# A change to a kernel

A Trainium2 kernel in raw Bass. Each change is traced through the code before it is run; then its result is given, and at the end why.

## The inputs

From the reference program:

~~~python
D_MODEL = 1024
BATCH = 1
SEQ = 1024
DEPTH = 1
CHUNK = 64
PLE_DIM = 256
EPS = 1e-6
LRU_WIDTH = D_MODEL // 2
LRU_BLOCKS = 8
LRU_BLOCK = LRU_WIDTH // LRU_BLOCKS
CONV_WIDTH = 4
LRU_C = 8.0
N_Q_HEADS = 8
N_KV_HEADS = 2
HEAD_DIM = 64
Q_GROUP = N_Q_HEADS // N_KV_HEADS
WINDOW = 128
WINDOW_CHUNKS = WINDOW // CHUNK
ATTN_WIDTH = N_Q_HEADS * HEAD_DIM
KV_WIDTH = N_KV_HEADS * HEAD_DIM
MIX_WIDTH = LRU_WIDTH + ATTN_WIDTH
IN_WIDTH = 2 * LRU_WIDTH + ATTN_WIDTH + 2 * KV_WIDTH
D_FF = 4 * D_MODEL
NEG_INF = -1e30
kernel_name = "hymba_rglru_swa_sink_alibi_block"
_drawn_inputs = setup_inputs
def setup_inputs(seed: int = 0) -> dict:
    key = jax.random.key(seed)
    ks = jax.random.split(key, 24)
    f32 = jnp.float32
    def nrm(k, shape, scale):
        return jax.random.normal(k, shape, f32) * scale
    def gain(k, shape):
        return 1.0 + 0.05 * jax.random.normal(k, shape, f32)
    a0 = jax.random.uniform(ks[10], (DEPTH, LRU_WIDTH), f32, 0.9, 0.999)
    base = a0 ** (1.0 / LRU_C)
    lam = jnp.log(base) - jnp.log1p(-base)
    return {
        "x": nrm(ks[0], (BATCH, SEQ, D_MODEL), 1.0),
        "p": nrm(ks[1], (DEPTH, BATCH, SEQ, PLE_DIM), 1.0),
        "g_mix": gain(ks[2], (DEPTH, D_MODEL)),
        "w_in": nrm(ks[3], (DEPTH, D_MODEL, IN_WIDTH), D_MODEL ** -0.5),
        "w_conv": nrm(ks[4], (DEPTH, CONV_WIDTH, LRU_WIDTH), CONV_WIDTH ** -0.5),
        "b_conv": nrm(ks[5], (DEPTH, LRU_WIDTH), 0.02),
        "w_lru_a": nrm(ks[6], (DEPTH, LRU_BLOCKS, LRU_BLOCK, LRU_BLOCK), LRU_BLOCK ** -0.5),
        "b_lru_a": nrm(ks[7], (DEPTH, LRU_WIDTH), 0.02),
        "w_lru_i": nrm(ks[8], (DEPTH, LRU_BLOCKS, LRU_BLOCK, LRU_BLOCK), LRU_BLOCK ** -0.5),
        "b_lru_i": nrm(ks[9], (DEPTH, LRU_WIDTH), 0.02),
        "lru_lambda": lam,
        "sinks": nrm(ks[11], (DEPTH, N_Q_HEADS), 0.5),
        "g_lru_out": gain(ks[12], (DEPTH, LRU_WIDTH)),
        "g_attn_out": gain(ks[13], (DEPTH, ATTN_WIDTH)),
        "w_out": nrm(ks[14], (DEPTH, MIX_WIDTH, D_MODEL), MIX_WIDTH ** -0.5),
        "g_ffn": gain(ks[15], (DEPTH, D_MODEL)),
        "w_ff1": nrm(ks[16], (DEPTH, D_MODEL, D_FF), D_MODEL ** -0.5),
        "w_ff2": nrm(ks[17], (DEPTH, D_FF, D_MODEL), D_FF ** -0.5),
        "g_ple": gain(ks[18], (DEPTH, D_MODEL)),
        "w_ple_gate": nrm(ks[19], (DEPTH, D_MODEL, D_MODEL), D_MODEL ** -0.5),
        "w_ple_proj": nrm(ks[20], (DEPTH, PLE_DIM, D_MODEL), PLE_DIM ** -0.5),
        "g_final": gain(ks[21], (D_MODEL,)),
    }
def setup_inputs(seed=0):
    import zlib
    import numpy as np
    out = dict(_drawn_inputs(seed))
    spreads = {}
    factors = {'b_lru_a': 21.369, 'b_lru_i': 8.0, 'g_ple': 25.929}
    for name, (base, spread) in spreads.items():
        noise = np.random.default_rng([zlib.crc32(name.encode()), seed]).standard_normal(out[name].shape)
        drawn = base * np.exp(spread * noise) if base else spread * noise
        out[name] = __import__('jax').numpy.asarray(drawn.astype(out[name].dtype))
    for name, factor in factors.items():
        out[name] = (out[name] * factor).astype(out[name].dtype)
    return out
~~~

## The kernel

This version passes the check below. Parts that the changes do not touch are left out, as marked.

~~~python
from contextlib import ExitStack
import numpy as np
import concourse.bass as bass
from concourse import mybir
F32 = mybir.dt.float32
F32R = mybir.dt.float32r
ALU = mybir.AluOpType
ACT = mybir.ActivationFunctionType
AX = mybir.AxisListType
P = 128
SEQ = 1024
D = 1024
KD = D // P
HALF = SEQ // 2
# ... lines 15 to 37 left out
PARTS = ((0, HALF), (HALF, HALF // 2), (HALF + HALF // 2, HALF // 2))
LAST = len(PARTS) - 1
# ... lines 40 to 57 left out
GATE_TOKENS = (PARTS[0], (HALF, HALF), PARTS[1], PARTS[2])
# ... lines 59 to 63 left out
POOL_OUT, DVE_OUT = (6, 7), range(6)
LAST_HALVES = PARTS[LAST][1] // P
# ... lines 66 to 76 left out
def build(nc, x, p, vectors, gates_w, w_in, w_out, w_ff1, w_ff2, w_ple_gate, w_ple_proj, alibi, out):
    ctx = ExitStack()
    with ctx:
# ... lines 80 to 85 left out
        XT, HH, HL, WH, WL, ST = 0, 32 * KB, 64 * KB, 96 * KB, 112 * KB, 128 * KB
        T, Y, G, Q = 144 * KB, 160 * KB, 176 * KB, 192 * KB
        KV = 208 * KB
        xT = at("xT", XT, [P, KD, SEQ])
# ... lines 90 to 136 left out
        r_fin = at("r_fin", KV, [P, SEQ])
# ... lines 138 to 145 left out
        for name, shape in (("r_mix", [P, SEQ]), ("ident", [P, P]), ("ones", [P, P]), ("vec", [P, NVEC]),
# ... lines 147 to 153 left out
        r_mix, ident, ones, vec = (small[n] for n in ("r_mix", "ident", "ones", "vec"))
# ... lines 155 to 158 left out
        (v_mix, v_conv, v_bconv, v_ba, v_bi, v_lam, v_lru, v_att, v_ffn, v_ple, v_fin, sink) = (
            vec[:, VEC[n]] for n in VEC)
        c_tanh, c_exp = lam[:, 4, :], lam[:, 5, :]
        bank = [ctx.enter_context(nc.psum_tensor(f"bank{i}", [P, HALF], F32)) for i in range(8)]
        x_in = [sem(f"x_in{i}") for i in range(8)]
        stage_in = [sem(f"stage_in{i}") for i in range(STAGES)]
        vec_in, gatew_in, bias_in, p_in = sem("vec_in"), sem("gatew_in"), sem("bias_in"), sem("p_in")
# ... lines 166 to 170 left out
        out_ready = [sem(f"out_ready{k}") for k in range(KD)]
# ... lines 172 to 199 left out
        fin_diagonal, fin_spread, fin_kept = (sem(n) for n in ("fin_diagonal", "fin_spread", "fin_kept"))
# ... lines 201 to 203 left out
        def half(hf):
            return slice(hf * HALF, (hf + 1) * HALF)
# ... lines 206 to 240 left out
        def main_bank(g):
            if g < L0:
                if g < 8:
                    return bank[g], None
                return bank[g % IN_BANKS], g - 8 if g < 12 else g - IN_BANKS
            if g < A0:
                i = (g - L0) % OUT_BANKS
                if g - L0 < OUT_BANKS:
                    return bank[i], max(q for q in range(L0) if q % IN_BANKS == i)
                return bank[i], g - OUT_BANKS
            i = A_BANKS[(g - A0) % 4]
            if g - A0 < 4:
                return bank[i], max(q for q in range(L0, A0) if (q - L0) % OUT_BANKS == i) if i < OUT_BANKS else None
            return bank[i], g - 4
        def in_group(g):
            if g < 8:
                return (g % 4) // 2, g // 4, g % 2
            return g // 4, (g % 4) // 2, g % 2
        def gate_block(i, n):
            m = n ^ i
            return slice(m * HD, (m + 1) * HD)
        def place(s):
            return (s % 2, s // 2) if s < 4 else (s // 2, s % 2)
        def piece_free(eng, n):
            if n < 2:
                eng.wait_ge(main_done, 6 + 2 * n)
            elif n < IN_PIECES:
                eng.wait_ge(main_done, 4 * (n + 1))
            elif n < IN_PIECES + 2:
                eng.wait_ge(main_done, L0 + 8 * (n - IN_PIECES + 1))
            else:
                eng.wait_ge(main_done, A0 + 12 + 4 * (n - IN_PIECES - 2))
        def tokens(part):
            return slice(PARTS[part][0], sum(PARTS[part]))
        def span(n):
            return (half(n % 2), HALF) if n < SS_FIN else (tokens(n - SS_FIN), PARTS[n - SS_FIN][1])
        def ring_tile(ring, q):
            return ring[:, q % RING, :] if q < SQ_BY[SS_FIN] else ring[:, q % RING, 0:PARTS[LAST][1]]
        def result(k, part):
            return xT[:, k, tokens(part)]
        def cell(q):
            m, t = CELLS[q]
# ... lines 283 to 292 stand in the diff
            first = tokens(LAST).start + c * P
            return r_fin[:, first:first + P]
        def cell_square(q):
            return sq2[:, (SQ_BY[SS_FIN - 1] + q) % RING, 0:cell(q)[3]]
        def add_square(eng, n, i, ring, total):
            q = SQ_BY[n] - SQ_TILES[n] + i
            if n >= 2 and i == 0:
                eng.wait_ge(ss_done, n - 1)
            eng.wait_ge(sq_done, q + 1)
            if q >= 1:
                eng.wait_ge(sq_used, q)
            dst, src = total[:, span(n)[0]], ring_tile(ring, q)
            if i == 0:
                eng.tensor_copy(dst, src).then_inc(sq_used, 1)
            else:
                eng.tensor_tensor(dst, dst, src, ALU.add).then_inc(sq_used, 1)
        block = ctx.enter_context(nc.Block())
        @block.sync
        def _(sp):
            def load_x(i):
                hf, k = i // 4, 2 * (i % 4)
                sp.dma_start(xT[:, k:k + 2, half(hf)], x.rearrange("(k p) t -> p k t", p=P)[:, k:k + 2, half(hf)]
                             ).then_inc(x_in[i], 16)
            def load_half(s, src):
                if s >= STAGES:
                    sp.wait_ge(w_split, s - STAGES + 1)
                sp.dma_start(stage[:, s % STAGES, :], src).then_inc(stage_in[s % STAGES], 16)
            def load_piece(n, w, i):
# ... lines 321 to 327 stand in the diff
                    x_in[1] if k == 2 else third_x_in, 16)
            for s in range(1, 4):
                if s > 1:
                    load_x(s)
                load_half(s, w_in[place(s)])
            for i in range(4, 8):
                load_x(i)
            for n in range(2, IN_PIECES):
                load_piece(n, w_in, n)
                if n == 2:
                    sp.dma_start(gate_w[:, :, :, :], gates_w).then_inc(gatew_in, 16)
            load_piece(IN_PIECES, w_out, 0)
            sp.wait_ge(y_normed, LT)
            sp.dma_start(bias[:, :], alibi).then_inc(bias_in, 16)
            for i in range(1, OUT_PIECES):
                load_piece(IN_PIECES + i, w_out, i)
            load_piece(FF_FIRST, w_ff1, 0)
            load_piece(FF_FIRST + 1, w_ff2, 0)
            def load_w1(b):
                for h in range(2):
                    sp.dma_start(w_raw[:, FF_FIRST % 2, h * HP:(h + 1) * HP], w_ff1[b, h]).then_inc(w1_in, 16)
            def load_w2(b):
                sp.wait_ge(ff2_done, 16 * b)
                for h in range(2):
                    sp.dma_start(w_raw[:, (FF_FIRST + 1) % 2, h * HP:(h + 1) * HP], w_ff2[b, h]).then_inc(w2_in, 16)
            sp.wait_ge(ff1_done, 4)
            load_w1(1)
            load_w2(1)
            with sp.Fori(2, FF_BLOCKS) as b:
                sp.wait_ge(prod_done, PRODUCTS * b - PRODUCTS)
                load_w1(b)
                load_w2(b)
            sp.wait_ge(prod_done, PRODUCTS * (FF_BLOCKS - 2) + 3)
            sp.dma_start(pT[:, :, :], p.rearrange("(k q) t -> q k t", q=P)).then_inc(p_in, 16)
            for h in range(2):
                sp.dma_start(pw_raw[:, h * HP:(h + 1) * HP], w_ple_proj[0, h]).then_inc(pw_in, 16)
            sp.wait_ge(prod_done, PRODUCTS * (FF_BLOCKS - 2) + 5)
            for i in range(GATE_PIECES):
                load_half(2 * (GATE_FIRST + i), w_ple_gate[i, 0])
                if i == 0:
                    sp.wait_ge(u_scaled, 4 * (FF_BLOCKS - 1))
                load_half(2 * (GATE_FIRST + i) + 1, w_ple_gate[i, 1])
            out_tiles = out.rearrange("(k p) t -> p k t", p=P)
            for part in range(LAST):
                for pair in range(KD // 2):
                    k = 2 * pair
                    sp.wait_ge(out_ready[k], part + 1)
                    sp.wait_ge(out_ready[k + 1], part + 1)
                    sp.dma_start(out_tiles[:, k:k + 2, tokens(part)], result(slice(k, k + 2), part)
                                 ).then_inc(out_done[pair], 16)
            for run in SP_STORES:
                for k in range(run.start, run.stop):
                    sp.wait_ge(out_ready[k], LAST + 1)
                sp.dma_start(out_tiles[:, run, tokens(LAST)], result(run, LAST)).then_inc(last_done, 16)
            for pair in range(KD // 2):
                sp.wait_ge(out_done[pair], 16 * LAST)
            sp.wait_ge(last_done, 16 * (len(SP_STORES) + len(ACT_STORES)))
        @block.gpsimd
        def _(pool):
            pool.memset(ident[:, :], 0.0).then_inc(pool_chain, 1)
            pool.memset(ones[:, :], 1.0).then_inc(consts, 1)
# ... lines 389 to 444 left out
            def w2_low(b):
                for h in range(2):
                    o = slice(h * HP, (h + 1) * HP)
                    pool.wait_ge(w2_high, 2 * b + (h - 1))
                    pool.tensor_tensor(w_lo[:, (FF_FIRST + 1) % 2, o], w_raw[:, (FF_FIRST + 1) % 2, o],
                                       w_hi[:, (FF_FIRST + 1) % 2, o], ALU.subtract).then_inc(w2_split, 1)
            pool.wait_ge(w_split, 2 * FF_FIRST + 3)
            low(2 * FF_FIRST + 3)
            pool.wait_ge(w_split, 2 * FF_FIRST + 4)
            pool.wait_ge(u_sq, RING_FREE + 3)
            pool.wait_ge(u_high, RING_FREE + 3)
            pool.tensor_tensor(u_lo[:, 0, half(1)], usq[:, 0, :], u_hi[:, 0, half(1)], ALU.subtract).then_inc(u_ready, 1)
            w1_low(1)
            pool.wait_ge(t_ready[3], LT)
            w2_low(1)
            w1_low(2)
            with pool.Fori(2, FF_BLOCKS - 1) as b:
                w2_low(b)
                w1_low(b + 1)
            w2_low(FF_BLOCKS - 1)
            sums(SS_PLE, sq2, acc2)
            low(2 * GATE_FIRST)
            low(2 * GATE_FIRST + 1)
            total_rest(pool, SS_PLE)
            low(2 * (GATE_FIRST + 1))
            low(2 * (GATE_FIRST + 1) + 1)
            sums(SS_PLE + 1, sq2, acc2)
            total_rest(pool, SS_PLE + 1)
            def final_add(q):
                m, t, tok, _ = cell(q)
                if m == 0:
                    pool.wait_ge(ss_done, SS_PLE + t + 1)
                pool.wait_ge(sq_done, SQ_BY[SS_FIN - 1] + q + 1)
                pool.wait_ge(sq_used, SQ_BY[SS_FIN - 1] + q)
                dst = acc2[:, tok]
                if m == 0:
                    pool.tensor_copy(dst, cell_square(q)).then_inc(sq_used, 1)
                else:
                    pool.tensor_tensor(dst, dst, cell_square(q), ALU.add).then_inc(sq_used, 1)
            for q in range(len(CELLS) - 2):
                final_add(q)
            pool.wait_ge(x_scaled, KD)
            pool.wait_ge(fin_kept, 1)
            for k in POOL_OUT:
                pool.tensor_tensor(result(k, LAST), xT[:, k, tokens(LAST)], r_fin[:, tokens(LAST)], ALU.mult
                                   ).then_inc(out_ready[k], 1)
        @block.tensor
        def _(pe):
            def passes(o, whi, wlo, hh, hl, first, last, onto=False):
                pe.matmul(o, whi, hh, start=first, stop=False, skip_group_check=onto)
                pe.matmul(o, whi, hl, start=False, stop=False, skip_group_check=onto)
                return pe.matmul(o, wlo, hh, start=False, stop=last, skip_group_check=onto)
            def group(g, n, kt, m, hf, k_h, h_first, ready, middle=None):
                cols = PIECE // kt
                o, before = main_bank(g)
                o = o[:, :]
                if before is not None:
                    pe.wait_ge(main_free, before + 1)
                for k in range(kt):
                    if ready and k == 0:
                        pe.wait_ge(w_split, 2 * n + 1)
                    if ready and k == kt // 2:
                        pe.wait_ge(w_split, 2 * n + 2)
                    if h_first is not None:
                        pe.wait_ge(h_ready, h_first + k + 1)
                    if middle is not None and k == kt // 2:
                        middle()
                    c = k * cols + m * P
                    sl = [w[:, n % 2, c:c + P] for w in (w_hi, w_lo)]
                    hh, hl = h_hi[:, k_h + k, half(hf)], h_lo[:, k_h + k, half(hf)]
                    last = passes(o, sl[0], sl[1], hh, hl, k == 0, k == kt - 1)
                last.then_inc(main_done, 1)
            def first_half():
                pe.wait_ge(first_high, 1)
                pe.wait_ge(h_high, H_MIX + 1)
                for m in range(2):
                    pe.matmul(bank[m][:, :], w_hi[:, 0, m * P:(m + 1) * P], h_hi[:, 0, half(0)], start=True,
                              stop=False)
                pe.wait_ge(first_low, 1)
                for m in range(2):
                    pe.matmul(bank[m][:, :], w_lo[:, 0, m * P:(m + 1) * P], h_hi[:, 0, half(0)], start=False,
                              stop=False)
                pe.wait_ge(h_ready, H_MIX + 1)
                for m in range(2):
                    pe.matmul(bank[m][:, :], w_hi[:, 0, m * P:(m + 1) * P], h_lo[:, 0, half(0)], start=False,
                              stop=False)
                for s in range(4):
                    n, h = place(s)
# ... lines 533 to 545 left out
            def sum_rows(n, total, b):
                if n >= 1:
                    pe.wait_ge(rms_done, n)
                tok, width = span(n)
                if n in SPLIT_SUMS:
# ... lines 551 to 553 left out
                    pe.matmul(bank[b][:, 0:width], ones_r[:, :], hi, start=True, stop=False)
                    pe.matmul(bank[b][:, 0:width], ones_r[:, :], lo, start=False, stop=True).then_inc(ss_done, 1)
                else:
                    pe.wait_ge(sq_used, SQ_BY[n])
                    pe.matmul(bank[b][:, 0:width], ones[:, :], total[:, tok], start=True, stop=True
# ... lines 559 to 628 left out
            for _ in range(WARM):
                pe.matmul(bank[7][:, 0:P], ones[:, :], ones[:, :], start=True, stop=True)
# ... lines 631 to 672 left out
            n1, n2 = FF_FIRST % 2, (FF_FIRST + 1) % 2
            def product(b, i):
                o = bank[(0, 1, 3, 2, 3, 0, 2)[i]][:, :]
                if i == 4:
                    pe.wait_ge(p5_read, b)
                if i == 5:
                    pe.wait_ge(p1_read, b)
                if i == 6:
                    pe.wait_ge(u3_made, b)
                pe.wait_ge(w1_split, PRODUCTS * b + (i + 1 - PRODUCTS))
                whi, wlo = left(i, w_hi, s_hi), left(i, w_lo, s_lo)
                hh, hl = right(i, h_hi, t_hi), right(i, h_lo, t_lo)
                for k in range(LT):
                    last = passes(o, whi[:, k, :], wlo[:, k, :], hh[:, k, :], hl[:, k, :], i < 4 and k == 0, k == LT - 1,
                                  i >= 4)
                last.then_inc(prod_done, 1)
            def ff2(b):
                for hf in range(2):
                    pe.wait_ge(u_ready, 4 * b + (2 * hf + 2 + RING_FREE))
                    for m in range(KD):
                        q = KD * hf + m
                        o = bank[4 + q % 4][:, :]
                        pe.wait_ge(y_added, 16 * b + (q + 1))
                        for k in range(2):
                            c = k * D + m * P
                            hh, hl = u_hi[:, k, half(hf)], u_lo[:, k, half(hf)]
                            last = passes(o, w_hi[:, n2, c:c + P], w_lo[:, n2, c:c + P], hh, hl, k == 0, k == 1)
                        last.then_inc(ff2_done, 1)
            pe.sem_inc(relu_done, 4)
            pe.sem_inc(y_added, 4)
            pe.wait_ge(rms_done, SS_ATT + 2)
            pe.wait_ge(w_split, 2 * (FF_FIRST + 1))
            for hf in range(2):
                for m in range(2):
                    pe.wait_ge(relu_done, 2 * hf + m + 1)
                pe.wait_ge(main_free, A0 + (14, 16)[hf])
                for k, m in [(k, m) for k in range(KD) for m in range(2)]:
                    if m == 0:
                        pe.wait_ge(ffn_ready, KD * hf + k + 1)
                    c = k * 256 + m * P
                    last = passes(bank[FIRST_FF[2 * hf + m]][:, :], w_hi[:, n1, c:c + P], w_lo[:, n1, c:c + P],
# ... lines 714 to 720 stand in the diff
            ff2(0)
            pe.wait_ge(relu_done, 4 + 4)
            for i in range(PRODUCTS):
                if i in (1, 2, 3, 6):
                    pe.wait_ge(t_ready[(0, 2, 1, 3, 0, 0, 4)[i]], LT)
                product(1, i)
            pe.wait_ge(w2_split, 2)
            ff2(1)
            with pe.Fori(2, FF_BLOCKS) as b:
                for i in range(PRODUCTS):
                    if i < 4:
                        pe.wait_ge((c11_read, u2_made, c12_made, c21_made)[i], b - 1)
                    product(b, i)
                pe.wait_ge(w2_split, 2 * b)
                ff2(b)
            pe.wait_ge(c11_read, FF_BLOCKS - 1)
            pe.wait_ge(u2_made, FF_BLOCKS - 1)
            pe.wait_ge(c12_made, FF_BLOCKS - 1)
            pe.wait_ge(c21_made, FF_BLOCKS - 1)
            def gate(q, middle=None):
                m, t, tok, width = cell(q)
                n = GATE_FIRST + m // 2
                if q >= 4:
                    pe.wait_ge(gate_scaled, q - 3)
                elif q < 2:
                    pe.wait_ge(pp_kept, 4 + q + 1)
                o = bank[GATE_BANKS[q % 4]][:, 0:width]
                for k in range(KD):
                    if m % 2 == 0 and k % 4 == 0:
                        pe.wait_ge(w_split, 2 * n + 1 + k // 4)
                    if m == 0:
                        pe.wait_ge(h_ready, H_PLE + KD * t + k + 1)
                    if middle is not None and k == 1:
                        middle()
                    c = k * 256 + (m % 2) * P
                    last = passes(o, w_hi[:, slot(n), c:c + P], w_lo[:, slot(n), c:c + P],
                                  h_hi[:, k, tok], h_lo[:, k, tok], k == 0, k == KD - 1)
                last.then_inc(gate_done, 1)
            def project(j, m, tok, width):
                if j == 0:
                    pe.wait_ge(pw_ready, 2)
# ... lines 762 to 765 left out
                    if j >= 4:
                        pe.wait_ge(pp_kept, j - 3)
                else:
                    o = bank[2 + j % 2]
                    if j < KD + 2:
                        pe.wait_ge(pp_kept, j - 1)
                    else:
                        pe.wait_ge(x_gated, 2 * CELLS.index(LATE_CELLS[j - KD - 2]) + 1)
                for k in range(2):
                    c = k * D + m * P
                    last = passes(o[:, 0:width], pw_hi[:, c:c + P], pw_lo[:, c:c + P],
                                  pT_hi[:, k, tok], pT_lo[:, k, tok], k == 0, k == 1)
                last.then_inc(ple_done, 1)
            for m in range(KD):
                project(m, m, half(0), HALF)
            pe.wait_ge(y_added, 4 + 16 * FF_BLOCKS)
            sum_rows(SS_PLE, acc2, 4)
            for q in range(0, len(CELLS), 2):
                gate(q)
                gate(q + 1, (lambda: sum_rows(SS_FIN + 1, acc2, 4)) if q == 16 else None)
                for i in (q, q + 1):
                    m, t, tok, width = cell(i)
                    if t > 0:
                        project(KD + LATE_CELLS.index(CELLS[i]), m, tok, width)
                if q == 2:
                    sum_rows(SS_PLE + 1, acc2, 4)
                if q == 12:
                    sum_rows(SS_FIN, acc2, 4)
            n = SS_FIN + LAST
            tok, width = span(n)
            pe.wait_ge(gate_scaled, len(CELLS) - 1)
            pe.wait_ge(sq_used, SQ_BY[n] - 2)
            pe.wait_ge(rms_done, n)
            def column_sums(c, src, first, last):
                return pe.matmul(bank[FIN_BANKS[c]][:, 0:1], src[:, c * P:(c + 1) * P], ones[:, 0:1], start=first, stop=last)
            for _ in range(WARM_END):
                pe.matmul(bank[5][:, 0:P], ones[:, :], ones[:, :], start=True, stop=True)
            for c in range(LAST_HALVES):
                column_sums(c, acc2[:, tok], True, False)
            pe.wait_ge(sq_done, SQ_BY[n] - 1)
            for c in range(LAST_HALVES):
                column_sums(c, ring_tile(sq2, SQ_BY[n] - 2), False, False)
# ... lines 808 to 817 stand in the diff
                n, h = place(s)
                act.wait_ge(stage_in[s % STAGES], stage_count(s))
                o = h * HP
                hi = w_hi[:, slot(n), o:o + HP]
                act.activation(hi, stage[:, s % STAGES, :], ACT.Copy).then_inc(w_high, 1)
            def stage_count(s):
                return 16 * (s // STAGES + 1)
            def split_high(i, src, scale, k, hf):
                dst = h_hi[:, k, half(hf)]
                if H_ATT <= i < H_PLE:
                    dst = by_chunk(dst)
                if scale is None:
                    act.activation(dst, src, ACT.Copy).then_inc(h_high, 1)
                else:
                    act.activation(dst, src, ACT.Copy, scale=scale).then_inc(h_high, 1)
            def square(q, ring, src):
                if q >= RING:
                    act.wait_ge(sq_used, q - RING + 1)
                act.activation(ring_tile(ring, q), src, ACT.Square).then_inc(sq_done, 1)
            def unit_square(u):
                act.wait_ge(o_read, u + 1)
                square(SQ_BY[SS_ATT - 1] + u, sq, qT[:, 2 * u:2 * u + 2, :, :].rearrange("p c j q -> p (c j q)"))
            def total_head(n):
                src, hi, _ = total_parts(n)
                act.wait_ge(sq_used, SQ_BY[n])
                act.activation(hi, src, ACT.Copy).then_inc(total_high, 1)
            def root(n, b, dst, width):
                act.wait_ge(ss_done, n + 1)
                tok, cols = span(n)
# ... lines 847 to 853 stand in the diff
            act.activation(w_hi[:, 0, 0:QP], stage[:, 0, 0:QP], ACT.Copy).then_inc(first_high, 1)
            act.wait_ge(vec_in, 16)
            act.wait_ge(first_x_in, 16)
            def mix_high(k, hf):
                if (k % 2 == 0) if hf or k > 1 else (k == 1):
                    act.wait_ge(x_in[4 * hf + k // 2], 16)
                if hf == 0 and k == 3:
                    act.wait_ge(third_x_in, 16)
                split_high(H_MIX + KD * hf + k, xT[:, k, half(hf)], v_mix[:, k:k + 1], k, hf)
            def mix_square(k, hf):
                square(KD * hf + k, sq, xT[:, k, half(hf)])
            mix_high(0, 0)
            mix_high(1, 0)
            act.wait_ge(stage_in[0], 16)
            act.activation(w_hi[:, 0, QP:HP], stage[:, 0, QP:HP], ACT.Copy).then_inc(w_high, 1)
            mix_high(2, 0)
            mix_square(0, 0)
            mix_high(3, 0)
            high(1)
            for k in range(1, 4):
                mix_square(k, 0)
            mix_high(4, 0)
            high(2)
            mix_high(5, 0)
            mix_square(4, 0)
            mix_high(6, 0)
            mix_square(5, 0)
            mix_high(7, 0)
            high(3)
            mix_square(6, 0)
            mix_square(7, 0)
            for k in range(KD):
                mix_high(k, 1)
                mix_square(k, 1)
                if k == 1:
                    act.activation(ones_r[:, :], ones[:, :], ACT.Copy).then_inc(ones_ready, 1)
                    total_head(SS_MIX)
            root(SS_MIX, 7, r_mix, D)
            total_head(SS_MIX + 1)
            root(SS_MIX + 1, 7, r_mix, D)
            act.wait_ge(lam_abs, 1)
# ... lines 895 to 914 left out
            for g in range(IN_GROUPS):
# ... lines 916 to 938 left out
                if 22 <= g < 26:
# ... lines 940 to 943 left out
                    act.activation(v[:, c:c + 4, :], bank[6 + i % 2][:, :].rearrange("p (c d) -> p c d", d=P), ACT.Copy
# ... lines 945 to 964 left out
            for u in range(UNITS):
# ... lines 966 to 968 left out
                act.activation(probT[:, 0:512], bank[6][:, :], ACT.Copy).then_inc(pt0_read, 1)
                if u == 0:
                    lru_high(1)
                if u == UNITS - 1:
                    act.wait_ge(pt_done, 2 * UNITS)
                    act.activation(probT[:, 512:1024], bank[7][:, :], ACT.Copy).then_inc(pt1_read, 1)
# ... lines 975 to 999 left out
            def ffn_split(k, hf):
# ... lines 1001 to 1003 left out
                act.activation(h_hi[:, k, half(hf)], xT[:, k, half(hf)], ACT.Copy, scale=v_ffn[:, k:k + 1]
                               ).then_inc(ffn_high, 1)
            def ffn_scale(k, hf):
# ... lines 1007 to 1009 left out
                act.activation(raw_h(k, hf), xT[:, k, half(hf)], ACT.Copy, scale=v_ffn[:, k:k + 1]
                               ).then_inc(ffn_scaled, 1)
            def ffn_square(k, hf):
                act.wait_ge(main_free, A0 + 8 * hf + k + 1)
                square(SQ_BY[SS_FFN + hf] - 8 + k, sq, xT[:, k, half(hf)])
# ... lines 1015 to 1055 left out
            def t_high_part(i):
                for k in range(LT):
# ... lines 1058 to 1060 left out
                    act.activation(t_hi[i][:, k, :], t_raw[i][:, k, :], ACT.Copy).then_inc(t_high[i], 1)
            def w1_high_part(b, i):
# ... lines 1063 to 1066 left out
                act.activation(left(i, w_hi, s_hi), left(i, w_raw, s_raw), ACT.Copy).then_inc(w1_high, 1)
# ... lines 1068 to 1071 left out
            def embedding_high():
                act.wait_ge(p_in, 16)
                for i in range(4):
                    act.activation(pT_hi[:, i % 2, half(i // 2)], pT[:, i % 2, half(i // 2)], ACT.Copy
                                   ).then_inc(pp_high, 1)
                act.wait_ge(pw_in, 32)
                for h in range(2):
                    o = slice(h * HP, (h + 1) * HP)
                    act.activation(pw_hi[:, o], pw_raw[:, o], ACT.Copy).then_inc(pw_high, 1)
            def ff_block(b, last=False):
# ... lines 1082 to 1084 left out
                act.activation(relu[:, 0, :], bank[0][:, :], ACT.Copy).then_inc(p1_read, 1)
                act.wait_ge(w2_in, 32 * b)
                for h in range(2):
                    o = slice(h * HP, (h + 1) * HP)
                    act.activation(w_hi[:, (FF_FIRST + 1) % 2, o], w_raw[:, (FF_FIRST + 1) % 2, o], ACT.Copy
                                   ).then_inc(w2_high, 1)
                act.wait_ge(prod_done, done + 3)
                act.activation(relu[:, 1, :], bank[3][:, :], ACT.Copy).then_inc(p5_read, 1)
# ... lines 1093 to 1095 left out
                act.activation(late[:, 0, :], bank[0][:, :], ACT.Copy).then_inc(c11_read, 1)
# ... lines 1097 to 1117 left out
            def ple_high(k, hf):
                act.wait_ge(y_added, 4 + 16 * (FF_BLOCKS - 1) + KD * hf + k + 1)
                split_high(H_PLE + KD * hf + k, xT[:, k, half(hf)], v_ple[:, k:k + 1], k, hf)
                square(SQ_BY[SS_PLE + hf] - 8 + k, sq2, xT[:, k, half(hf)])
            def keep(m):
                act.wait_ge(ple_done, m + 1)
                act.activation(kept[:, m, :], bank[m % 4][:, :], ACT.Copy).then_inc(pp_kept, 1)
# ... lines 1125 to 1138 left out
            root(SS_PLE, 4, r_mix, D)
            for k in range(6, KD):
                ple_high(k, 1)
            def sigmoid(q):
                act.wait_ge(gate_scaled, q + 1)
                g = gt[:, q % 2, 0:cell(q)[3]]
                act.activation(g, g, ACT.Sigmoid).then_inc(gate_sig, 1)
            def final_square(q):
                m, _, tok, _ = cell(q)
                act.wait_ge(x_gated, 2 * (q + 1))
                act.wait_ge(sq_used, SQ_BY[SS_FIN - 1] + q - 1)
                act.activation(cell_square(q), xT[:, m, tok], ACT.Square).then_inc(sq_done, 1)
            def final_scale(k):
                if k < KD - 1:
                    act.wait_ge(sq_done, SQ_BY[SS_FIN - 1] + CELLS.index((k, 1 if k < 4 else 3)) + 1)
                else:
                    act.wait_ge(last_square, 1)
                x_k = xT[:, k, tokens(LAST)]
                act.activation(scaled(k), x_k, ACT.Copy, scale=v_fin[:, k:k + 1]).then_inc(x_scaled, 1)
            for q in range(len(CELLS)):
                if q in (14, 17):
                    root(SS_FIN + (q == 17), 4, r_fin, D)
                sigmoid(q)
                if q == 0:
                    total_head(SS_PLE + 1)
                if q == 3:
                    root(SS_PLE + 1, 4, r_mix, D)
                if q in (5, 7):
                    act.wait_ge(gate_done, q + 1)
                    gate_high(GATE_FIRST + 2 + (q == 7))
                if q == len(CELLS) - 1:
                    act.activation(lam[:, 2, :], ones[:, 0:LT], ACT.Sqrt)
                    final_square(q - 1)
                    final_scale(KD - 2)
                elif q % 2 == 1:
                    final_square(q - 1)
                    final_square(q)
                if 16 <= q < 19:
                    for k in (2 * (q - 16), 2 * (q - 16) + 1):
                        final_scale(k)
            for c in range(LAST_HALVES):
                act.wait_ge(ss_done, SS_FIN + LAST + c + 1)
# ... lines 1181 to 1186 stand in the diff
                act.dma_start(out.rearrange("(k p) t -> p k t", p=P)[:, run, tokens(LAST)], result(run, LAST)
                              ).then_inc(last_done, 16)
        @block.vector
        def _(dve):
            chained = [0]
            def link(ins):
                chained[0] += 1
                ins.then_inc(dve_chain, 1)
                dve.wait_ge(dve_chain, chained[0])
            def split_low(i, src, scale, k, hf):
                dve.wait_ge(h_high, i + 1)
                o, hi = h_lo[:, k, half(hf)], h_hi[:, k, half(hf)]
                if H_ATT <= i < H_PLE:
                    o, hi = by_chunk(o), by_chunk(hi)
                if scale is None:
                    dve.tensor_tensor(o, src, hi, ALU.subtract).then_inc(h_ready, 1)
                else:
                    dve.scalar_tensor_tensor(out=o, in0=src, scalar=scale, in1=hi, op0=ALU.mult,
                                             op1=ALU.subtract).then_inc(h_ready, 1)
            def w_low(s):
                n, h = place(s)
                o = h * HP
                dve.wait_ge(w_split, s)
                dve.wait_ge(w_high, s + 1)
                dve.tensor_tensor(w_lo[:, slot(n), o:o + HP], stage[:, s % STAGES, :], w_hi[:, slot(n), o:o + HP],
                                  ALU.subtract).then_inc(w_split, 1)
            def invert(n, dst):
                dve.wait_ge(rms_done, n + 1)
                link(dve.reciprocal(dst[:, span(n)[0]], dst[:, span(n)[0]]))
            def evac(g):
                n, hf, m = in_group(g)
                dve.wait_ge(main_done, g + 1)
                if n < 2:
                    dst = lx(2 * n + m)[:, half(hf)]
                elif n < 4:
                    dst = gl[:, 2 * (n - 2) + m, half(hf)]
                elif n == 4:
                    dst = (kT, vT)[m][:, PAD + hf * HALF:PAD + (hf + 1) * HALF]
                else:
                    dst = q_tile(2 * (n - 5) + m, hf)
                src, r = main_bank(g)[0][:, :], r_mix[:, half(hf)]
                if n >= 5:
# ... lines 1229 to 1281 left out
            dve.wait_ge(vec_in, 16)
            def mix_low(k, hf):
                split_low(H_MIX + KD * hf + k, xT[:, k, half(hf)], v_mix[:, k:k + 1], k, hf)
# ... lines 1285 to 1369 left out
            def add_l(g):
                n, hf, m = g // 8, (g % 8) // 4, g % 4
                dve.wait_ge(main_done, L0 + g + 1)
                dst = xT[:, 4 * n + m, half(hf)]
# ... lines 1374 to 1458 left out
            def add_a(g):
                hf, k = g // 8, g % 8
                dve.wait_ge(main_done, A0 + g + 1)
                dst = xT[:, k, half(hf)]
                dve.tensor_tensor(dst, main_bank(A0 + g)[0][:, :], dst, ALU.add).then_inc(main_free, 1)
            def ffn_low(k, hf):
                dve.wait_ge(ffn_high, KD * hf + k + 1)
                dve.scalar_tensor_tensor(out=h_lo[:, k, half(hf)], in0=xT[:, k, half(hf)], scalar=v_ffn[:, k:k + 1],
# ... lines 1467 to 1570 left out
            def add_ff(b, q):
                hf, m = q // KD, q % KD
                dve.wait_ge(ff2_done, 16 * b + (q + 1))
                dst = xT[:, m, half(hf)]
# ... lines 1575 to 1609 left out
            for q in range(16):
# ... lines 1611 to 1620 left out
                elif q >= KD:
                    k = q - KD
                    split_low(H_PLE + k, xT[:, k, half(0)], v_ple[:, k:k + 1], k, 0)
            for i in range(6):
                split_low(H_PLE + KD + i, xT[:, i, half(1)], v_ple[:, i:i + 1], i, 1)
            invert(SS_PLE, r_mix)
            def gate_scale(q):
                _, _, tok, width = cell(q)
# ... lines 1629 to 1631 left out
                dve.tensor_tensor(gt[:, q % 2, 0:width], bank[GATE_BANKS[q % 4]][:, 0:width], r_mix[:, tok], ALU.mult
                                  ).then_inc(gate_scaled, 1)
            def gate_add(q):
                m, t, tok, width = cell(q)
                g, x_q = gt[:, q % 2, 0:width], xT[:, m, tok]
# ... lines 1637 to 1640 left out
                else:
                    j = KD + LATE_CELLS.index(CELLS[q])
                    dve.wait_ge(ple_done, j + 1)
                    projected = bank[2 + j % 2][:, 0:width]
# ... lines 1645 to 1647 left out
            def out_tile(k, part):
                dve.scalar_tensor_tensor(out=result(k, part), in0=xT[:, k, tokens(part)], scalar=v_fin[:, k:k + 1],
                                         in1=r_fin[:, tokens(part)], op0=ALU.mult, op1=ALU.mult
                                         ).then_inc(out_ready[k], 1)
            for q in range(0, len(CELLS), 2):
                gate_scale(q)
                if q == 0:
                    for i in range(6, KD):
                        split_low(H_PLE + KD + i, xT[:, i, half(1)], v_ple[:, i:i + 1], i, 1)
                if q == 14:
                    invert(SS_FIN, r_fin)
                if q == 16:
                    for k in (2, 3, 4):
                        out_tile(k, 0)
                if q == 18:
                    for k in (6, 7):
                        out_tile(k, 0)
                    for k in (0, 1):
                        out_tile(k, 1)
                gate_scale(q + 1)
                if q == 16:
                    invert(SS_FIN + 1, r_fin)
                gate_add(q)
                gate_add(q + 1)
                if q == 2:
                    invert(SS_PLE + 1, r_mix)
                if q in (4, 6):
                    for h in range(2):
                        w_low(2 * (GATE_FIRST + 2 + (q == 6)) + h)
                if q == 14:
                    for k in (0, 1):
                        out_tile(k, 0)
                if q == 16:
                    out_tile(5, 0)
            q = len(CELLS) - 1
            x_last = xT[:, cell(q)[0], cell(q)[2]]
            dve.wait_ge(x_gated, 2 * (q + 1))
            dve.wait_ge(sq_used, SQ_BY[SS_FIN - 1] + q - 1)
            dve.tensor_tensor(cell_square(q), x_last, x_last, ALU.mult).then_inc(last_square, 1)
            for k in range(2, KD - 2):
                out_tile(k, 1)
            dve.wait_ge(rms_done, SS_FIN + LAST + LAST_HALVES)
            columns = lam[:, 3, 0:LAST_HALVES]
            dve.reciprocal(columns, columns).then_inc(fin_ready, 1)
            dve.wait_ge(fin_ready, 1)
            for c in range(LAST_HALVES):
                dve.tensor_scalar(fin_diag(c), ident[:, :], fin_column(c), None, ALU.mult).then_inc(fin_diagonal, 1)
# ... lines 1695 to 1703 stand in the diff
                                  ).then_inc(out_ready[k], 1)
def kernel(**inputs):
    import concourse.bacc as bacc
    from concourse.bass_utils import run_bass_kernel_spmd
    f = {n: np.asarray(a) for n, a in inputs.items()}
    def pieces(w, kt):
        rows, cols = w.shape
        c = PIECE // kt
        w = w.reshape(rows // (kt * P), 2, kt // 2, P, cols // c, c)
        return np.ascontiguousarray(w.transpose(0, 4, 1, 3, 2, 5).reshape(-1, 2, P, HP))
    heads = np.arange(ATT).reshape(NKV, NQ // NKV, HD).transpose(1, 0, 2).ravel()
    w_in = f["w_in"][0]
    o2, o3 = 2 * LRU, 2 * LRU + ATT
    w_in = np.concatenate([w_in[:, :o2], w_in[:, o3:], w_in[:, o2:o3][:, heads]], axis=1)
    w_out = np.concatenate([f["w_out"][0][:LRU], f["w_out"][0][LRU:][heads]], axis=0)
    gates_w = np.zeros((P, 2, LT, P), np.float32)
    for i, n in enumerate(("w_lru_a", "w_lru_i")):
        for j in range(LT):
            for b in range(2):
                gates_w[b * HD:(b + 1) * HD, i, j, b * HD:(b + 1) * HD] = f[n][0, 2 * j + b]
    sinks = f["sinks"][0].reshape(NKV, 1, 2, 2).repeat(2, axis=1).transpose(3, 0, 1, 2).reshape(2, 1, 8).repeat(
        HD, axis=1).reshape(P, 8)
    columns = {n: f[n].reshape(-1, P).T for n in VEC if n != "sinks"}
    columns["g_attn_out"] = f["g_attn_out"][0][heads].reshape(-1, P).T
    columns["sinks"] = sinks
    arrays = {
        "x": np.ascontiguousarray(f["x"][0].T),
        "p": np.ascontiguousarray(f["p"][0, 0].T),
        "vectors": np.ascontiguousarray(np.concatenate([columns[n] for n in VEC], axis=1)),
        "gates_w": gates_w,
        "w_in": pieces(w_in, KD),
        "w_out": pieces(w_out, LT),
        "w_ff1": pieces(f["w_ff1"][0], KD),
        "w_ff2": pieces(f["w_ff2"][0], 2),
        "w_ple_gate": pieces(f["w_ple_gate"][0], KD),
        "w_ple_proj": pieces(f["w_ple_proj"][0], 2),
    }
    head = (4 * np.arange(2)[None, :, None] + 2 * np.arange(2)[None, None, :]
            + np.repeat(np.arange(2), HD)[:, None, None])
    dist = np.abs(CHUNK + np.tile(np.arange(CHUNK), 2)[:, None] - np.arange(2 * CHUNK)[None, :])
    arrays["alibi"] = (-(2.0 ** -(head + 1.0))[:, :, :, None] * dist[:, None, None, :]).reshape(P, 512).astype(
# ... lines 1745 to 1752 left out
~~~

## The check

Each version is built for the chip and then run in the instruction-level simulator with its race detector on. The run must end, and the outputs must be finite and agree with the reference within bounds. A version can fail by a data race, a semaphore race, a deadlock, NaN or inf, wrong values, a read of memory that it has not written, or a refusal by the build. The simulator fills memory that was never written with NaN and refuses most reads of bytes that still belong to an earlier tile.

## Change 1, to the kernel above

~~~diff
--- before.py
+++ after.py
@@ -283,10 +283,7 @@
             first, width = GATE_TOKENS[t]
             return m, t, slice(first, first + width), width
         def scaled(k):
-            width = PARTS[LAST][1]
-            if k in POOL_OUT:
-                return xT[:, k, tokens(LAST)]
-            return bank[(7, 0, 1)[k // 2]][:, k % 2 * width:(k % 2 + 1) * width]
+            return xT[:, k, tokens(LAST)]
         def fin_column(c):
             return lam[:, 3, c:c + 1]
         def fin_diag(c):
@@ -321,7 +318,7 @@
                 for h in range(2):
                     load_half(2 * n + h, w[i, h])
             sp.dma_start(stage[:, 0, 0:QP], w_in[0, 0, :, 0:QP]).then_inc(first_w_in, 16)
-            sp.dma_start(xT[:, 1, half(0)], x[P:2 * P, half(0)]).then_inc(x_in[0], 16)
+            sp.dma_start(vec[:, :], vectors).then_inc(vec_in, 16)
             sp.dma_start(stage[:, 0, QP:HP], w_in[0, 0, :, QP:HP]).then_inc(stage_in[0], 16)
             for k in (2, 3):
                 sp.dma_start(xT[:, k, half(0)], x[k * P:(k + 1) * P, half(0)]).then_inc(
@@ -714,7 +711,7 @@
                                   h_hi[:, k, half(hf)], h_lo[:, k, half(hf)], k == 0, k == KD - 1)
                     if k == KD - 1:
                         last.then_inc(ff1_done, 1)
-                    if hf == 0 and m == 1 and k == 6:
+                    if hf == 1 and m == 1 and k == 0:
                         sum_rows(SS_FFN + 1, acc, 7)
             pe.wait_ge(rms_done, SS_FFN + 2)
             pe.wait_ge(w_split, 2 * (FF_FIRST + 2))
@@ -808,10 +805,11 @@
             pe.wait_ge(last_square, 1)
             for c in range(LAST_HALVES):
                 column_sums(c, ring_tile(sq2, SQ_BY[n] - 1), False, True).then_inc(ss_done, 1)
-            for c in range(LAST_HALVES):
-                pe.wait_ge(fin_diagonal, c + 1)
-                pe.matmul(bank[6][:, c * P:(c + 1) * P], ones[:, :], fin_diag(c), start=True, stop=True
-                          ).then_inc(fin_spread, 1)
+            for b in (6, 7):
+                for c in range(LAST_HALVES):
+                    pe.wait_ge(fin_diagonal, c + 1)
+                    pe.matmul(bank[b][:, c * P:(c + 1) * P], ones[:, :], fin_diag(c), start=True, stop=True
+                              ).then_inc(fin_spread, 1)
         @block.scalar
         def _(act):
             def high(s):
@@ -847,7 +845,7 @@
                 act.activation(dst[:, tok], bank[b][:, 0:cols], ACT.Sqrt, bias=eps[:, 0:1],
                                scale=1.0 / width).then_inc(rms_done, 1)
             act.dma_start(xT[:, 0, half(0)], x[0:P, half(0)]).then_inc(first_x_in, 16)
-            act.dma_start(vec[:, :], vectors).then_inc(vec_in, 16)
+            act.dma_start(xT[:, 1, half(0)], x[P:2 * P, half(0)]).then_inc(x_in[0], 16)
             act.wait_ge(consts, 3)
             act.activation(lam[:, 2, :], ones[:, 0:LT], ACT.Square)
             act.wait_ge(first_w_in, 16)
@@ -1181,6 +1179,8 @@
                 act.activation(fin_column(c), bank[FIN_BANKS[c]][:, 0:1], ACT.Sqrt, bias=eps[:, 0:1], scale=1.0 / D
                                ).then_inc(rms_done, 1)
             final_scale(KD - 1)
+            act.wait_ge(fin_spread, 2 * LAST_HALVES)
+            act.activation(r_fin[:, tokens(LAST)], bank[7][:, 0:PARTS[LAST][1]], ACT.Copy).then_inc(fin_kept, 1)
             for run in ACT_STORES:
                 for k in range(run.start, run.stop):
                     act.wait_ge(out_ready[k], LAST + 1)
@@ -1695,9 +1695,7 @@
             for k in range(KD - 2, KD):
                 out_tile(k, 1)
             dve.wait_ge(fin_spread, LAST_HALVES)
-            r_last = r_fin[:, tokens(LAST)]
-            dve.tensor_copy(r_last, bank[6][:, 0:PARTS[LAST][1]]).then_inc(fin_kept, 1)
-            dve.wait_ge(fin_kept, 1)
+            r_last = bank[6][:, 0:PARTS[LAST][1]]
             dve.wait_ge(x_scaled, KD - 2)
             for k in DVE_OUT:
                 dve.tensor_tensor(result(k, LAST), scaled(k), r_last, ALU.mult
~~~

### Trace

1. Hunks in order.
- `scaled(k)`: always `xT[:, k, tokens(LAST)]`; k 0 to 5 formerly lay in banks 7, 0, 1.
- SP prologue: `vec` load with `vec_in` replaces the x tile 1 load with `x_in[0]`.
- PE first feed-forward group: `sum_rows(SS_FFN + 1, acc, 7)` moves from hf 0, m 1, k 6 to hf 1, m 1, k 0.
- PE tail: the spread is made in banks 6 and 7, so `fin_spread` reaches 4.
- ACT prologue: the x tile 1 load comes here.
- ACT tail: waits `fin_spread` 4, copies bank 7 into `r_fin[:, tokens(LAST)]`, increments `fin_kept`.
- DVE tail: copy and its wait removed; `r_last` is bank 6.

2. Constants. `PARTS` is (0,512), (512,256), (768,256), so LAST = 2, `tokens(LAST)` is 768:1024 and `LAST_HALVES` is 2. `GATE_TOKENS` has t = 0: 0:512, 1: 512:1024, 2: 512:768, 3: 768:1024. The `CELLS` list is left out, but `CELLS.index((k, 1 if k < 4 else 3))` shows that tile k's last columns belong to t = 1 for k < 4 and to t = 3 otherwise.

3. Can the in-place scale destroy x before its square is taken? `final_scale(0)` runs on ACT at q = 16 and first waits `sq_done` for the count of cell (0,1). The square of that cell is on ACT too, and increments `sq_done` on completion. The same wait covers 1 to 6. For k = 4 and 5 at q = 18 the squares named must already be issued by ACT or it would block on itself; that wait is unchanged. k = 7 waits `last_square`, incremented by the DVE square of `x_last`. Every square is read out before its tile is overwritten.

4. Are there other readers of those columns? `out_tile(k, 1)` for k 2 to 7 may run later on DVE, but reads 512:768 only. SP stores parts 0 and 1 from 0:768. `gate_add` of the cell precedes its `x_gated`, and the square waited for that. Nothing overlaps 768:1024.

5. Does DVE read the scaled tiles in time? `dve.wait_ge(x_scaled, KD - 2)` asks for 6. ACT alone increments it, in order k = 0,1 / 2,3 / 4,5, then 6, then 7. A count of 6 therefore means tiles 0 to 5, exactly `DVE_OUT`. The multiply writes `result(k, LAST)` at the same addresses as its first input with the same pattern; each element is read before its own write. Pool takes 6 and 7 after `x_scaled` 8, as before.

6. Operand legality. DVE `tensor_tensor` now has xT (SBUF) and bank 6 (PSUM), fp32. The Trainium skill's PSUM page allows VectorE one tensor input from PSUM, and this has one. Pool reads xT and `r_fin`, both SBUF. ACT reads PSUM and writes SBUF, which is legal.

7. Spread matmuls by hand. b = 6: c 0 waits `fin_diagonal` 1, writes bank 6 columns 0:128, `fin_spread` 1; c 1 waits 2, columns 128:256, `fin_spread` 2. b = 7: the same waits already hold, counts 3 and 4. All are start=True, stop=True. Starting c 1 clears the bank's bits but not data, and nothing accumulates later, so columns 0:128 keep their value. DVE's wait for 2 could only be met by the two bank 6 products, since one engine increments and matmuls complete in program order as the Trainium skill's TensorE page states. PE then works in bank 7 while DVE reads bank 6: different banks.

8. Who held bank 7 before? Formerly ACT put scaled tiles 0 and 1 there from q = 16 on, and that write is gone. `FIN_BANKS` and `GATE_BANKS` are left out. A gate result in bank 7 would have been read by DVE before `fin_diagonal`: the last gate's `gate_scaled` feeds the sigmoid, `x_gated`, then `last_square`, which PE waits for. A column sum in bank 7 would be consumed by the ACT root before `rms_done`, on which the diagonal depends. Either way the b = 7 write lies behind the read.

9. The diagonals live in `r_fin[:, first:first + P]`, columns 768:1024: the very bytes the ACT copy overwrites. Could bank 7's second product still be reading them? `act.wait_ge(fin_spread, 2 * LAST_HALVES)` is 4, all four products complete. The source `bank[7][:, 0:256]` has both halves written by then. DVE no longer touches those columns of `r_fin` after the diagonals.

10. `fin_kept`: one producer, ACT; one remaining waiter, Pool, which needs 1. The DVE wait was removed with the copy, and DVE no longer reads the copy. Cycle check: ACT waits on PE, PE on DVE's `fin_diagonal`, DVE on `rms_done` from roots issued earlier on ACT, and `last_square` precedes them on DVE. ACT's store waits on `out_ready` follow the copy that Pool needs. The chain ends.

11. Prologue. `x_in[0]` gets one 16, now from ACT's queue; `mix_high(1, 0)` waits 16. `vec_in` gets one 16 from SP; ACT and DVE wait 16. Both DMAs are issued before any wait on their queue and name the same destinations. No two DMAs share either semaphore, so the issuing engine changes no meaning.

12. The moved sum. At hf 1, m 1, k 0 PE has already passed `relu_done` 3 and 4 (met by `pe.sem_inc(relu_done, 4)`), `main_free` A0+16 and `ffn_ready` 9. Could bank 7 hold an open group? `FIRST_FF` is left out. Yet before the change the sum sat in hf 0 and the only printed wait for its root, `rms_done` SS_FFN + 2, stands after both halves. With bank 7 in `FIRST_FF[2:4]`, hf 1 would overwrite it beside ACT's read unless an unseen chain orders them. The printed lines give no evidence that bank 7 is in it.

13. Could the later position deadlock? That needs `ffn_ready` 9 to depend on the root of SS_FFN + 1. `ffn_split`, `ffn_scale` and `ffn_low` build the operand from xT and `v_ffn` with no r factor, so data needs no root. `ffn_square(k, 1)` needs `main_free` up to A0+16, which PE awaits anyway. The ACT order in lines 1015 to 1055 is left out and stays a remainder of doubt. After the loop, `rms_done` SS_FFN + 2 still protects bank 7 before `ff2(0)` writes it.

14. Weighing. No printed line yields a fault. The riskiest new access is ACT overwriting the diagonals in `r_fin`, closed by `act.wait_ge(fin_spread, 2 * LAST_HALVES)`. The residual risk is the moved sum: an unseen issue order giving a deadlock first, or a bank clash second. The version is expected to pass.

Verdict before the run: it passes the check (chance of passing: 84 in 100).

### Result

The version failed with a semaphore race.

~~~text
SemaphoreRace: Pool (I-619) increments semaphore 133:out_ready6 from 2 to 3 and is not ordered after SP (I-262)'s wait for it >= 2, which can be met by DVE (I-5922) (incremented it to 2) and also by this update: on hardware the wait may pass after either.
~~~

## Trying a fix

The message names `out_ready[6]`: SP waits for 2 before storing part 1, and Pool's multiply raises the count from 2 to 3. DVE's `out_tile(6, 0)` and `out_tile(6, 1)` make the first two increments. Before the change, DVE's `tensor_copy` after `out_tile(6, 1)` and `out_tile(7, 1)` incremented `fin_kept`, so Pool's wait followed them. Now ACT increments it after `fin_spread` 4. That chain reaches DVE only at `fin_diagonal`, issued before these two `out_tile` calls. The moved `fin_kept` increment thus leaves Pool's update ordered after neither SP's wait nor the second DVE increment. `out_ready[7]` has the same gap. A repair must place Pool's increment after DVE's two; a wait at Pool's multiply covers both tiles and keeps ACT's copy and DVE's direct read of bank 6.

~~~diff
--- before.py
+++ after.py
@@ -484,4 +484,5 @@
             pool.wait_ge(fin_kept, 1)
             for k in POOL_OUT:
+                pool.wait_ge(out_ready[k], LAST)
                 pool.tensor_tensor(result(k, LAST), xT[:, k, tokens(LAST)], r_fin[:, tokens(LAST)], ALU.mult
                                    ).then_inc(out_ready[k], 1)
~~~

`LAST` is 2, so Pool updates each of tiles 6 and 7 only after the two DVE increments that SP's wait counts. Tiles 0 to 5 take all three increments from DVE in order. The new wait cannot deadlock: DVE issues both `out_tile` calls before its `fin_spread` wait and needs nothing from Pool there. The remaining risk is a second fault among the moved loads, the moved sum or bank 7, hidden by the first report. Chance of passing: 92 in 100.

The patched version passed the check.

The run bears out that waiting for `LAST` at Pool's multiply closes the race; it tested the moved loads, moved sum and bank 7 only together, and not on a chip. The patch cures the fault and gives up overlap of each of Pool's two products with DVE's part 1 product of the same tile. "reaches DVE only at `fin_diagonal`" is false: `last_square` reaches DVE too, earlier. "must place" is too strong: order after SP's wait would also do.

## Why change 1 failed

An increment that a wait does not count is safe if it is ordered after that wait, or after the increments that the wait counted. SP's `sp.wait_ge(out_ready[k], part + 1)` sets that demand, and before the change the DVE copy's `fin_kept` met it.

A chip could be harmed. If DVE lags, SP can store columns 512:768 of tiles 6 and 7 before `out_tile(7, 1)` has written its tile. DVE has little work left there, so this is improbable, but no semaphore forbids it.

The trace in hindsight. Step 10 went wrong. It said "The DVE wait was removed with the copy, and DVE no longer reads the copy" and counted `fin_kept` as one producer and one waiter. It assumed that `fin_kept` carried only the data in `r_fin`, not the order of DVE's earlier increments.

Step 4 had set down that the `out_tile(k, 1)` calls may run late, but tested only overlap of columns. No step counted the increments of `out_ready[k]`; step 10 names it only for ACT's store waits. Step 14's "No printed line yields a fault" is therefore false as well. The printed lines sufficed: `for k in range(KD - 2, KD): out_tile(k, 1)` stands after the `fin_diagonal` loop, both engines end in `.then_inc(out_ready[k], 1)`, and SP waits for `part + 1`.

Step 12 closed the bank 7 question with "The printed lines give no evidence", an absence rather than an ordering. Nothing in the results faults that place, and the patched version keeps the moved sum.

To carry over. When a change moves a semaphore's increment to another engine, list every instruction the old producer had finished by then. For each counter that both the old producer and an engine waiting on the moved semaphore increment, check that the waiting engine's increment is still ordered after the wait that does not count it, or after the increments which that wait counts.
